# A change to a kernel

A Trainium2 kernel in Tile. Each change is traced through the code before it is run; then its result is given, and at the end why.

## The inputs

From the reference program:

~~~python
D_MODEL = 1024
BATCH = 1
SEQ = 512
DEPTH = 1
DEC_BATCH = 8
DEC_SEQ = 1
PAST_LEN = 4096
PAGE_SIZE = 128
RET_HEADS = 4
RET_DK = 128
RET_DV = 128
GDN_HEADS = 4
GDN_DK = 128
GDN_DV = 128
CONV_W = 4
D_FF = 2816
CHUNK = 64
ROPE_BASE = 10000.0
EPS = 1e-6
RET_QK = RET_HEADS * RET_DK
RET_V = RET_HEADS * RET_DV
GDN_QK = GDN_HEADS * GDN_DK
GDN_V = GDN_HEADS * GDN_DV
CONV_DIM = 2 * GDN_QK + GDN_V
SPLITS = (RET_QK, RET_QK, RET_V, RET_V, CONV_DIM, GDN_V, GDN_HEADS, GDN_HEADS, D_MODEL, D_MODEL)
D_IN = sum(SPLITS)
kernel_name = "hybrid_retention_gdn_macaron_step"
_drawn_inputs = setup_inputs
def setup_inputs(seed: int = 0) -> dict:
    key = jax.random.key(seed)
    ks = iter(jax.random.split(key, 40))
    f32 = jnp.float32
    L = DEPTH
    def nrm(shape, scale):
        return scale * jax.random.normal(next(ks), shape, f32)
    def gain(n):
        return 1.0 + nrm((L, n), 0.02)
    return {
        "x_prompt": nrm((BATCH, SEQ, D_MODEL), 1.0),
        "x_sample": nrm((DEC_BATCH, DEC_SEQ, D_MODEL), 1.0),
        "state_ret": nrm((L, DEC_BATCH, RET_HEADS, RET_DK, RET_DV), 0.1),
        "state_gdn": nrm((L, DEC_BATCH, GDN_HEADS, GDN_DK, GDN_DV), 0.1),
        "state_conv": nrm((L, DEC_BATCH, CONV_W - 1, CONV_DIM), 1.0),
        "ffn1_pre_g": gain(D_MODEL),
        "ffn1_post_g": gain(D_MODEL),
        "ffn1_w_gate": nrm((L, D_MODEL, D_FF), D_MODEL ** -0.5),
        "ffn1_w_up": nrm((L, D_MODEL, D_FF), D_MODEL ** -0.5),
        "ffn1_w_down": nrm((L, D_FF, D_MODEL), D_FF ** -0.5),
        "mix_pre_g": gain(D_MODEL),
        "mix_post_g": gain(D_MODEL),
        "w_in": nrm((L, D_MODEL, D_IN), D_MODEL ** -0.5),
        "ret_norm_g": gain(RET_V),
        "gdn_conv_w": nrm((L, CONV_W, CONV_DIM), CONV_W ** -0.5),
        "gdn_a_log": jnp.log(jax.random.uniform(next(ks), (L, GDN_HEADS), f32, 1.0, 16.0)),
        "gdn_dt_bias": nrm((L, GDN_HEADS), 0.5),
        "gdn_norm_g": gain(GDN_DV),
        "w_ret_branch": nrm((L, RET_V, D_MODEL), RET_V ** -0.5),
        "w_gdn_branch": nrm((L, GDN_V, D_MODEL), GDN_V ** -0.5),
        "w_out": nrm((L, D_MODEL, D_MODEL), D_MODEL ** -0.5),
        "ffn2_pre_g": gain(D_MODEL),
        "ffn2_post_g": gain(D_MODEL),
        "ffn2_w_gate": nrm((L, D_MODEL, D_FF), D_MODEL ** -0.5),
        "ffn2_w_up": nrm((L, D_MODEL, D_FF), D_MODEL ** -0.5),
        "ffn2_w_down": nrm((L, D_FF, D_MODEL), D_FF ** -0.5),
    }
def setup_inputs(seed=0):
    import zlib
    import numpy as np
    out = dict(_drawn_inputs(seed))
    spreads = {}
    factors = {'ffn1_post_g': 3.809,
     'mix_post_g': 10.763,
     'ret_norm_g': 19.582,
     'gdn_norm_g': 25.565,
     'ffn2_pre_g': 17.769,
     'ffn2_post_g': 34.286}
    for name, (base, spread) in spreads.items():
        noise = np.random.default_rng([zlib.crc32(name.encode()), seed]).standard_normal(out[name].shape)
        drawn = base * np.exp(spread * noise) if base else spread * noise
        out[name] = __import__('jax').numpy.asarray(drawn.astype(out[name].dtype))
    for name, factor in factors.items():
        out[name] = (out[name] * factor).astype(out[name].dtype)
    return out
~~~

## The kernel

This version passes the check below. Parts that the changes do not touch are left out, as marked.

~~~python
import numpy as np
import concourse.bass as bass
import concourse.tile as tile
from concourse import mybir
from contextlib import ExitStack
F32 = mybir.dt.float32
F32R = mybir.dt.float32r
AF = mybir.ActivationFunctionType
ALU = mybir.AluOpType
AX = mybir.AxisListType
PSUM = bass.MemoryType.PSUM
DRAM = bass.MemoryType.DRAM
P = 128
D = 1024
KD = D // P
SEQ = 512
DEC = 8
TOK = SEQ + DEC
FF = 2816
KF = FF // P
H = 4
NCH = SEQ // P
CONV_W = 4
PAST = 4096
EPS = 1e-6
DK_SCALE = 128 ** -0.5
HC = TOK // 2
HALVES = ((0, HC), (HC, HC))
BRANCH_HALVES = ((0, 256), (256, TOK - 256))
PIECES, PW = 3, -(-HC // 3)
PIECE_AT = [i * (HC - PW) // (PIECES - 1) for i in range(PIECES)]
KH = KD // 2
PAD = CONV_W - 1
TURN = 48
WARM = 11
RAW_BUFS, SPLIT_BUFS, AHEAD = 2, 9, 2
SUM_LAG = 6
SLOTS = 68
RET_WAIT = 5
PLAIN = {1: 3, 2: 4}
SPLIT_H = (8, 21)
LEAD = 3
GATE_COLS = 72
LATER = {
    ("begin", 0): {2: 2},
    ("decode_gdn", 0): {1: 8, 2: 2},
    ("down_operands", 0): {9: -3},
    ("down_operands", 1): {5: -1},
    ("finish_head", 1): {3: 1},
# ... lines 50 to 86 left out
V_RNORM, V_GNORM, V_CONV, V_ALOG, V_DT = 48, 52, 53, 101, 105
V_COLS = 109
RQ, RK, RV, RG, CQ, CK, CV, GZ, GR, GG, GAB = range(11)
STATES_FROM = (RG, 3)
def proj_order():
    order = [(GAB, 0)]
    for group in ((CK, CQ, CV), (RQ, RK, RV), (RG,), (GZ,)):
        order += [(kind, h) for h in range(H) for kind in group]
    for kind in (GR, GG):
        order += [(kind, m) for m in range(KD)]
    return order
def units():
    out = []
    for f in (1, 2):
        out += [(f"gu{f}", j, 0, 8) for j in range(LEAD if f == 1 else 0, 2 * PLAIN[f])]
        out += [("seven", f, m, i) for m, i in stream(PLAIN[f])]
        for d in range(KD):
            rest = [(f"dn{f}", d, 8, 15), (f"dn{f}", d, 15, 22)]
            if d in (0, KD - 1):
                out += rest + [(f"dn{f}", d, 0, 8)]
            else:
                out += rest
                if d % 2 == 0:
                    out += [("down7", f, d - 1, i) for i in range(7)]
        if f == 1:
            n = len(proj_order()) - 2 * KD
            out += [("win", i, 0, 8) for i in range(n + 2 * KD)]
            out += [("wbr", i, 0, 8) for i in range(KD)]
            out += [("wo", m, 0, 8) for m in range(KD)]
    return out
DOWN7 = ((0, "B11"), (2, "B21"), (4, "T4"), (0, "N"), (1, "T3"), (0, "T1"), (3, "B22"))
SEVEN = ((0, "B11", 0), (2, "T3", 1), (0, "T2", 3), (2, "T4", 4), (1, "B21", 5), (0, "T1", 6), (0, "B22", 9))
def stream(first):
    at = []
    for m in range(first, KF):
        for i, (_, _, place) in enumerate(SEVEN):
            if m == KF - 1 and i == 4:
                place = 6.5
            at.append((7 * m + place, m, i))
    return [(m, i) for _, m, i in sorted(at)]
class Both:
    def __init__(self, a, b):
        self.lists, self.n = (a, b), KF - KD
    def __len__(self):
        a, b = self.lists
        return len(a) + (len(b) if len(a) == self.n else 0)
    def __getitem__(self, k):
        return self.lists[0][k] if k < self.n else self.lists[1][k - self.n]
class Kernel:
    def __init__(self, ctx, tc, a):
        self.tc, self.nc, self.a = tc, tc.nc, a
        nc = tc.nc
        pool = lambda name, **kw: ctx.enter_context(tc.tile_pool(name=name, **kw))
        self.cpool = pool("const", bufs=1)
        self.big = pool("big", bufs=SLOTS)
        self.raw = pool("raw", bufs=RAW_BUFS)
        self.whl = pool("whl", bufs=SPLIT_BUFS)
        self.wk = pool("wk", bufs=2)
        self.sm = pool("small", bufs=8)
        self.ps = pool("ps", bufs=8, space=PSUM)
        self.dram = pool("scratch", bufs=1, space=DRAM)
        self.n = 0
        self.unit_list = units()
        self.group, g, pairs = [], -1, {}
        for u in self.unit_list:
            if u[0] not in ("seven", "down7"):
                g += 1
                self.group.append(g)
                continue
            if u[0:3] not in pairs:
                g += 1
                pairs[u[0:3]] = g
            self.group.append(pairs[u[0:3]])
        self.group.append(g + 1)
        self.first_of = {}
        for j, g in enumerate(self.group):
            self.first_of.setdefault(g, j)
        self.loaded, self.begun = {}, {}
        self.split_done = {}
        self.raw_next = self.split_next = self.use_next = 0
        self.slots_used = 0
        self.freed = []
        self.sums_due = []
        self.hold_sums, self.pairs_upto = False, 0
        self.rooted = False
        self.ahead = 0
        self.tasks = []
        self.spawned = {}
        self.hold = False
        self.leads = 0
        self.now = 0
    def spawn(self, gen):
        key = gen.__name__
        nth = self.spawned.get(key, 0)
        self.spawned[key] = nth + 1
        later = LATER.get((key, nth), {})
        self.tasks.append([self.now + later.get(0, 0), gen, later, 0])
    def tick(self):
        self.now += 1
        self.add_sums()
        self.prefetch()
        for t in list(self.tasks):
            if t[0] <= self.now:
                try:
                    steps = next(t[1])
                    if steps:
                        t[3] += 1
                        steps += t[2].get(t[3], 0)
                    t[0] = self.now + max(steps, 1)
                except StopIteration:
                    self.tasks.remove(t)
    def finish(self):
        while self.tasks:
            self.tick()
    def name(self, s):
        self.n += 1
        return f"{s}_{self.n}"
    def slot(self, name, shape=(P, TOK), dt=F32):
        return self.big.tile(list(shape), dt, tag="b", name=self.name(name))
    def work(self, tag, n):
        bufs = {"t": 2, "s": 2, "u": 3, "v": 1, "q": 2, "c": 1}.get(tag, 1)
        return self.wk.tile([P, n], F32, tag=tag, name=self.name(tag), bufs=bufs)
    def small(self, name, shape):
        return self.sm.tile(list(shape), F32, tag="s", name=self.name(name))
    def const(self, name, shape):
        return self.cpool.tile(list(shape), F32, name=self.name(name))
    def bank(self, name):
        return self.ps.tile([P, 512], F32, tag="p", name=self.name(name))
    def dbank(self, name, n):
        return self.bank(name)[:, 0:n]
    def load_to(self, j):
        nc, a = self.nc, self.a
        while self.raw_next < min(self.group[min(j, len(self.unit_list))] + RAW_BUFS, self.group[-1]):
            u = self.unit_list[self.first_of[self.raw_next]]
            if u[0] == "seven":
                w, m = a[f"gu{u[1]}"], u[2]
                s1, s3, a22 = self.begun.pop((u[1], m), None) or self.begin_pair(u[1], m)
                t = self.raw.tile([P, KD, P], F32, tag="raw", name=self.name("raw"))
                nc.sync.dma_start(out=t, in_=w[2 * m])
                t = [t[:, 0:KH], s3, None, a22, t[:, KH:KD], s1, None]
            elif u[0] == "down7":
                t = []
                for d in (u[2], u[2] + 1):
                    raw = self.raw.tile([P, KD, P], F32, tag="raw", name=self.name("raw"))
                    nc.sync.dma_start(out=raw, in_=a[f"dn{u[1]}"][d, :, 0:KD, :])
                    t += [raw[:, 0:KH], raw[:, KH:KD]]
            else:
                kind, m, k0, k1 = u
                t = self.raw.tile([P, k1 - k0, P], F32, tag="raw", name=self.name("raw"))
# ... lines 236 to 238 left out
    def begin_pair(self, f, m, lag=SUM_LAG):
        dma, w = self.nc.sync.dma_start, self.a[f"gu{f}"]
        s1, s3, a22 = (self.slot(x, (P, KH, P)) for x in ("s1", "s3", "a22"))
        dma(out=s3, in_=w[2 * m, :, 0:KH])
        dma(out=s1, in_=w[2 * m + 1, :, 0:KH])
        dma(out=a22, in_=w[2 * m + 1, :, KH:KD])
        g = self.group[self.unit_list.index(("seven", f, m, 0))]
        self.sums_due.append((self.now + lag, g, s3, w[2 * m + 1, :, 0:KH]))
        self.sums_due.append((self.now + lag, g, s1, w[2 * m + 1, :, KH:KD]))
        return s1, s3, a22
    def add_sums(self, upto=-1):
        while self.sums_due and (self.sums_due[0][0] <= self.now and not self.hold_sums or self.sums_due[0][1] <= upto):
            _, _, out, term = self.sums_due.pop(0)
            self.nc.gpsimd.dma_start(out=out, in_=term, accum_op=ALU.add)
    def cost(self, j):
        return 1 if self.unit_list[j][0] in ("seven", "down7") else 2
    def prefetch(self, force=False, most=9):
        if self.hold and not force:
            return
        free = SPLIT_BUFS + sum(1 for t in self.freed if force or t + 2 <= self.now)
        last = self.split_next + most
        while self.split_next < min(last, len(self.unit_list)):
            j = self.split_next
            seven = self.cost(j) == 1
            if self.unit_list[j][0] == "seven" and (self.hold_sums or j >= self.pairs_upto) and not force:
                break
            ahead = 8 if seven and self.ahead else self.ahead
            ahead += j > 0 and not seven and self.unit_list[j - 1][0] == "down7"
            if self.unit_list[j][0][:2] == "dn" and self.unit_list[j][1] == KD - 1:
                ahead += 2
            if j >= self.use_next + ahead or self.slots_used + self.cost(j) > free:
                break
            if self.unit_list[j][0] == "down7":
                self.split_down7(j)
            elif seven:
                self.split_seven(j)
            else:
                nk = self.unit_list[j][3] - self.unit_list[j][2]
                self.split(j, [slice(0, nk)])
            self.load_to(self.split_next)
    def started(self, j):
        self.split_next += 1
        self.slots_used += self.cost(j)
    def split(self, j, parts):
        if j not in self.split_done:
            self.load_to(j)
            nk = self.unit_list[j][3] - self.unit_list[j][2]
            self.split_done[j] = tuple(self.whl.tile([P, nk, P], F32R, tag="w", name=self.name("w" + t)) for t in ("hi", "lo"))
            self.started(j)
        t = self.loaded[self.group[j]]
        hi, lo = self.split_done[j]
# ... lines 290 to 295 left out
    def split_seven(self, j):
# ... lines 297 to 303 left out
        if i == s2:
            t[s2] = self.slot("s2", (P, KH, P))
            nc.vector.scalar_tensor_tensor(out=t[s2], in0=t[5], scalar=-1.0, in1=t[0], op0=ALU.mult, op1=ALU.subtract)
        w = self.whl.tile([P, 2, KH, P], F32R, tag="w", name=self.name("w7"))
        self.split_done[j] = (w[:, 0], w[:, 1])
        self.started(j)
        nc.scalar.copy(w[:, 0], t[i])
        nc.vector.tensor_tensor(w[:, 1], t[i], w[:, 0].bitcast(F32), ALU.subtract)
        if i == 4:
            t[s4] = self.slot("s4", (P, KH, P))
            nc.vector.tensor_tensor(t[s4], t[4], t[s2], ALU.subtract)
    def split_down7(self, j):
# ... lines 316 to 324 left out
        src = (a11, a12, a22, a11, a21, a22, a12)[i]
        w = self.whl.tile([P, 2, KH, P], F32R, tag="w", name=self.name("w7"))
        self.split_done[j] = (w[:, 0], w[:, 1])
        self.started(j)
        self.nc.scalar.copy(w[:, 0], src)
        tt(w[:, 1], src, w[:, 0].bitcast(F32), ALU.subtract)
    def next_unit(self):
        i = self.use_next
        self.use_next += 1
        self.prefetch()
        while i not in self.split_done:
            self.prefetch(True, 1)
        return self.split_done.pop(i)
    def release(self, n=2):
        self.freed += [self.now] * n
    def passes(self, w, k, xhl, ps, first, last, more=False):
        hi, lo = w
        xh, xl = xhl
        mm = self.nc.tensor.matmul
        ps = ps[0 : hi.shape[2]]
        mm(ps, hi[:, k, :], xh, start=first, stop=False, skip_group_check=more)
        mm(ps, hi[:, k, :], xl, start=False, stop=False, skip_group_check=more)
        mm(ps, lo[:, k, :], xh, start=False, stop=last, skip_group_check=more)
    def product(self, ws, xs, name, release=1, halves=HALVES):
        ps = [self.dbank(name, n) for _, n in halves]
        steps = [(w, i, k) for w, ks in ws for i, k in enumerate(ks)]
        last = len(steps) - 1
        for s, (w, i, k) in enumerate(steps):
            for hf in range(2):
                while len(xs[hf]) <= k:
                    self.tick()
                self.passes(w, i, xs[hf][k], ps[hf], s == 0, s == last)
            if s == last or steps[s + 1][0] is not w:
                self.release(2 * release)
            self.tick()
        return ps
    def staged(self, jobs, size, xs, name, done, by_k):
        count = 0
        steps = [None] * len(jobs)
        for hf in range(2):
            n = HALVES[hf][1]
            ps = [None] * len(jobs)
            order = [(j, s) for j in range(len(jobs)) for s in range(size)]
            if by_k:
                order = [(j, s) for s in range(size) for j in range(len(jobs))]
            for j, s in order:
                if steps[j] is None:
                    steps[j] = [(w, i, k) for w, ks in jobs[j]() for i, k in enumerate(ks)]
                w, i, k = steps[j][s]
                while len(xs[hf]) <= k:
                    self.tick()
                if ps[j] is None:
                    ps[j] = self.dbank(name, n)
                last = s == size - 1
                self.passes(w, i, xs[hf][k], ps[j], s == 0, last)
                if hf and (last or steps[j][s + 1][0] is not w):
                    self.release()
                count += 1
                if count % 2 == 0:
                    self.tick()
                if last:
                    done(j, hf, ps[j])
    def root(self, ps, n, scale, plus=None):
        m = self.small("ms", [P, n])
        if plus is None:
            self.nc.vector.tensor_scalar(m[0:PW], ps[0:PW, 0:n], scale, EPS, ALU.mult, ALU.add)
        else:
            self.nc.vector.scalar_tensor_tensor(out=m[0:PW], in0=ps[0:PW, 0:n], scalar=scale, in1=plus, op0=ALU.mult, op1=ALU.add)
        r = self.small("rs", [P, n])
        self.nc.gpsimd.tensor_tensor(r[0:PW], m[0:PW], self.mhalf[0:PW].to_broadcast([PW, n]), ALU.pow)
        return m, r
    def sums(self, ps, acc, n):
        for c in range(n):
            c0 = c // PIECES * HC + PIECE_AT[c % PIECES]
            self.nc.tensor.matmul(ps[0:PW, c : c + 1], acc[:, c0 : c0 + PW], self.ones[:, 0:1], start=True, stop=True)
    def spread(self, r):
        pb = self.bank("rb")
        for c, c0 in enumerate(PIECE_AT):
            self.nc.tensor.matmul(
                pb[:, c0 : c0 + PW], r[0:PW, c : c + 1].to_broadcast([PW, P]), self.ident[0:PW, 0:PW], start=True, stop=True
            )
        return pb[:, 0:HC]
    def rstd(self, acc, scale, wait, plus, split=False):
        ps = self.bank("ss")
        self.sums(ps, acc, PIECES)
        _, r = self.root(ps, PIECES, scale, plus)
        if split:
            yield 1
            self.prefetch(True, 1)
            wait -= 1
        yield wait
        return self.spread(r)
    def x_tiles(self):
        return [[self.slot("x", (P, 2, HC)) for _ in range(KH)] for _ in range(2)]
    def x_of(self, k, hf):
        if self.x_whole is not None:
            return self.x_whole[k][:, hf * HC : (hf + 1) * HC]
        return self.x[hf][k // 2][:, k % 2]
    def split_x(self, k, hf, gcol):
        nc = self.nc
        c0, n = HALVES[hf]
        x = self.x_of(k, hf)
        g = self.vec[:, gcol + k : gcol + k + 1]
        t = self.slot("xhl", (P, 2, n), F32R)
        hi, lo = t[:, 0], t[:, 1]
        nc.scalar.activation(hi, x, AF.Copy, scale=g)
        nc.vector.scalar_tensor_tensor(out=lo, in0=x, scalar=g, in1=hi.bitcast(F32), op0=ALU.mult, op1=ALU.subtract)
        return hi, lo
    def square_sum(self, acc, src, hf, first, eng):
        nc = self.nc
        n = HALVES[hf][1]
        if first:
            nc.scalar.activation(acc, src, AF.Square)
        else:
            sq = self.work("s", n)
            nc.scalar.activation(sq, src, AF.Square)
            eng.tensor_tensor(acc, acc, sq, ALU.add)
    def square(self, k, hf, eng):
        c0, n = HALVES[hf]
        x, out = self.x_of(k, hf), self.sq[k][:, c0 : c0 + n]
        if eng is self.nc.scalar:
            eng.activation(out, x, AF.Square)
        else:
            eng.tensor_tensor(out, x, x, ALU.mult)
    def pre_rms(self, xs, r, plus):
        nc = self.nc
        self.sq = sq = [self.slot("sq") for _ in range(KD)]
        for hf in range(2):
            for k in range(KD):
                while len(xs[hf]) <= k:
                    yield 0
                self.square(k, hf, nc.scalar)
        for k in range(1, KD):
            nc.vector.tensor_tensor(sq[0], sq[0], sq[k], ALU.add)
        while not self.leads:
            yield 0
        yield 4
        yield from self.inverse_rms(sq[0], r, plus)
    def inverse_rms(self, acc, r, plus, held=False):
        nc = self.nc
        ps = self.bank("ss")
        self.sums(ps, acc, 2 * PIECES)
        m, s = self.root(ps, 2 * PIECES, 1.0 / D)
        if plus is not None:
            nc.vector.tensor_scalar(plus[0:PW], m[0:PW], EPS, None, ALU.mult)
        self.rooted = True
        self.hold = held
        if held:
            self.hold_sums = False
        yield 4
        out = self.wk.tile([P, TOK], F32, tag="rb", name=self.name("rb"), bufs=1)
        for hf, (c0, n) in enumerate(HALVES):
            pb = self.spread(s[:, hf * PIECES : (hf + 1) * PIECES])
            if hf:
                nc.vector.tensor_copy(out[:, c0 : c0 + n], pb)
            else:
                nc.scalar.copy(out[:, c0 : c0 + n], pb)
                if held:
                    yield 1
        for hf, (c0, n) in enumerate(HALVES):
            r[hf] = out[:, c0 : c0 + n]
        self.hold_sums = False
    def post_last(self, pairs, acc, sq, hf, plus):
        nc = self.nc
        tt, mm = nc.vector.tensor_tensor, nc.tensor.matmul
# ... lines 490 to 501 left out
        _, r = self.root(ps, PIECES, 1.0 / D, plus)
        banks = []
        def begin(upto):
            while len(banks) < upto:
                banks.append(self.dbank("xo", HC))
                mm(banks[-1], self.ident, self.x_of(len(banks) - 1, hf), start=True, stop=False, skip_group_check=True)
# ... lines 508 to 533 left out
        c0, n = HALVES[hf]
        cs = slice(c0, c0 + n)
# ... lines 536 to 564 left out
        def add(z, hf, x, y):
            c = self.work("t", HC)
            tt(c, x, y, ALU.add)
            done(z, hf, c)
# ... lines 569 to 594 left out
    def down(self, xin, pieces, gpost, gnext, held, plus=None, plus_next=None, x_from=None, seven=None):
# ... lines 596 to 598 left out
        xs, r = [[], []], [None, None]
# ... lines 600 to 623 left out
        def job():
            ws, k = [], 0
            for cnt in pieces:
                ws.append((self.next_unit(), range(k, k + cnt)))
                k += cnt
            return ws
        def load_x():
            self.x, self.x_whole = self.x_tiles(), None
            for hf in range(2):
                for k in range(0, KD, 2):
                    nc.sync.dma_start(out=self.x[hf][k // 2], in_=x_from[:, hf, k : k + 2])
# ... lines 635 to 640 left out
        if seven:
# ... lines 642 to 648 left out
            for d in range(1, KD - 1, 2):
                self.down_pair(rest, D, lambda z, hf, c: evac(d + z, hf, c), load_x if d == KD - 3 else None)
        self.staged([job] * held, sum(pieces), xin, "dn", lambda j, hf, ps: evac(KD - held + j, hf, ps), False)
        return xs, r
    def first_units(self, xs, name, groups):
        n = sum(len(g) for g in groups)
        ws, banks = [None] * n, [[None, None] for _ in range(n)]
        early = [self.slot("early") for _ in range(n // 2)]
        for hf, (c0, cols) in enumerate(HALVES):
            for group in groups:
                ps = {}
                for k in range(KD):
                    for j in group:
                        if ws[j] is None:
                            ws[j] = self.next_unit()
                        while len(xs[hf]) <= k:
                            self.tick()
                        if j not in ps:
                            ps[j] = self.dbank(name, cols)
                        self.passes(ws[j], k, xs[hf][k], ps[j], k == 0, k == KD - 1)
                    if len(group) > 1 or k % 2:
                        self.tick()
                for j in group:
                    banks[j][hf] = ps[j]
                    if hf:
                        self.release()
                    else:
                        rows = slice(0, ws[j][0].shape[2])
                        banks[j][0] = early[j // 2][rows, j % 2 * HC : j % 2 * HC + cols]
                        self.nc.scalar.copy(banks[j][0], ps[j][rows])
                if hf:
                    self.leads += 1
        return banks
    def begin_pairs(self, f):
        for m in range(PLAIN[f], PLAIN[f] + 2):
            self.begun[f, m] = self.begin_pair(f, m, 24 if f == 1 and m > PLAIN[f] else SUM_LAG)
    def token_factors(self, xs, r, gcol, F, f):
        nc = self.nc
        while len(xs[1]) < KD or f == 2 and not self.rooted:
            yield 0
        if f == 2:
            self.begin_pairs(f)
        tt, stt = nc.vector.tensor_tensor, nc.vector.scalar_tensor_tensor
        for k in range(KH):
            x11, x12, x21, x22 = (self.x_of(z, hf) for z in (k, k + KH) for hf in range(2))
            g1, g2 = (self.vec[:, gcol + z : gcol + z + 1] for z in (k, k + KH))
            ta, tb = self.slot("ta", (P, 2, HC)), self.slot("tb", (P, 2, HC))
            d = self.slot("xd", (P, 2, HC))
            nc.scalar.activation(d[:, 0], x22, AF.Copy, scale=g2)
            tt(d[:, 1], x11, x12, ALU.subtract)
            stt(out=ta[:, 1], in0=x12, scalar=g1, in1=d[:, 0], op0=ALU.mult, op1=ALU.subtract)
            nc.scalar.activation(ta[:, 0], d[:, 1], AF.Copy, scale=g1)
            stt(out=tb[:, 0], in0=x11, scalar=g1, in1=ta[:, 1], op0=ALU.mult, op1=ALU.subtract)
            stt(out=tb[:, 1], in0=x21, scalar=g2, in1=tb[:, 0], op0=ALU.mult, op1=ALU.subtract)
            yield 1
            for t, names in ((ta, ("T1", "T3")), (tb, ("T2", "T4"))):
                hi, lo = self.slot("th", (P, 2, HC), F32R), self.slot("tl", (P, 2, HC), F32R)
                nc.scalar.copy(hi, t)
                tt(lo, t, hi.bitcast(F32), ALU.subtract)
                for z in range(2):
                    F[names[z]].append((hi[:, z], lo[:, z]))
            F["B11"].append(xs[0][k])
            F["B21"].append(xs[0][k + KH])
            F["B22"].append(xs[1][k + KH])
            if f == 1 and not k:
                while not self.rooted:
                    yield 0
            elif f == 1 and k == 1:
                while r[1] is None:
                    yield 0
                yield 2
            elif f == 1 and k == KH - 2:
                self.pairs_upto = 2 * PLAIN[1] - LEAD + 2
            yield 2
        self.pairs_upto = len(self.unit_list)
    def product7(self, table, F, name, banks, i):
        b, tokens = table[i][:2]
        w = self.next_unit()
        new = banks[b] is None
        if new:
            banks[b] = self.dbank(name, HC)
        for k in range(KH):
            while len(F[tokens]) <= k:
                self.tick()
            self.passes(w, k, F[tokens][k], banks[b], new and k == 0, k == KH - 1, not new)
# ... lines 734 to 736 left out
    def ffn(self, plain, xs, r, gpre, gpost, gnext, plus, plus_next, x_from):
# ... lines 738 to 741 left out
        D = {x: [] for x in ("B11", "B21", "B22", "T1", "T3", "N", "T4")}
        F = {x: [] for x in ("B11", "B21", "B22", "T1", "T2", "T3", "T4")}
        def made(m, h):
            if SPLIT_H[0] <= m < SPLIT_H[1]:
                yield 1
                yield from split_h(h)
            else:
                late[m] = h
        def split_h(h):
            hh = self.slot("hh", (P, TOK), F32R)
            hl = self.slot("hl", (P, TOK), F32R)
            nc.scalar.copy(hh, h)
            yield 1
            tt(hl, h, hh.bitcast(F32), ALU.subtract)
            for hf, (c0, n) in enumerate(HALVES):
                rest[hf].append((hh[:, c0 : c0 + n], hl[:, c0 : c0 + n]))
# ... lines 758 to 772 left out
        def pair(m):
            h = self.slot("h")
            v = {}
            banks = [None] * 3
            def at(i):
                a, b, c = banks
                if i == 0:
# ... lines 780 to 802 left out
            def first(t):
                yield 1
                s = self.work("s", HC)
                nc.scalar.activation(s, t, AF.Silu)
                yield 1
                tt(h[:, 0:HC], v["c21"], s, ALU.mult)
            def second(t):
                yield 1
                s = self.work("s", HC)
                nc.scalar.activation(s, t, AF.Silu)
                yield 1
                tt(h[:, HC:TOK], v["c22"], s, ALU.mult)
                yield from made(m, h)
            return banks, at
        self.spawn(self.token_factors(xs, r, gpre, F, 1 if x_from is self.a["xT"] else 2))
        if x_from is self.a["xT"]:
            lead = self.front(xs, r)
            self.spawn(hidden(0, *lead[0:2]))
            half = [None, None]
            def up(j, hf, ps):
                half[hf] = ps
                if hf:
                    self.spawn(hidden(1, lead[2], half))
            self.staged([lambda: [(self.next_unit(), range(KD))]], KD, xs, "u", up, False)
            done = 2
        else:
            lead = self.first_units(xs, "g", ((0, 1), (2, 3)))
            def leads():
                for j in range(0, len(lead), 2):
                    yield from hidden(j // 2, *lead[j : j + 2])
            self.spawn(leads())
            done = 2
        for m in range(done, plain):
            pg = self.product([(self.next_unit(), range(KD))], xs, "g")
            pu = self.product([(self.next_unit(), range(KD))], xs, "u")
            if m < plain - 1:
                self.spawn(hidden(m, pg, pu))
        while r[0] is None or r[1] is None:
            self.tick()
        pairs = {}
        for n, (m, i) in enumerate(stream(plain)):
            if n == 3:
                self.spawn(hidden(plain - 1, pg, pu))
            if m not in pairs:
                pairs[m] = pair(m)
            banks, at = pairs[m]
            self.product7(SEVEN, F, "sv", banks, i)
            at(i)
        def parts(src, name):
            t = self.slot(name, (P, 2, HC), F32R)
            nc.scalar.copy(t[:, 0], src)
            tt(t[:, 1], src, t[:, 0].bitcast(F32), ALU.subtract)
            return t[:, 0], t[:, 1]
        def down_operands():
            while len(rest[1]) < SPLIT_H[1] - SPLIT_H[0] or len(late) < KF - SPLIT_H[1] + SPLIT_H[0]:
                yield 0
            for m in range(SPLIT_H[1], KF):
# ... lines 860 to 887 left out
    def run(self):
        nc, a = self.nc, self.a
        c = self.cpool
        warm = c.tile([P, 1], F32, name="warm")
        nc.gpsimd.memset(warm, 0.0)
        nc.scalar.activation(warm, warm, AF.Silu)
        self.vec = c.tile([P, V_COLS], F32, name="vec")
        nc.sync.dma_start(out=self.vec, in_=a["vec"])
        self.ones = c.tile([P, P], F32, name="ones")
        nc.gpsimd.memset(self.ones, 1.0)
        self.mhalf = c.tile([P, 1], F32, name="mhalf")
# ... lines 899 to 909 left out
        self.cst = c.tile([P, 3, P], F32, name="cst")
# ... lines 911 to 913 left out
        self.gh = c.tile([P, 16], F32, name="gh")
# ... lines 915 to 917 left out
        xs, r = [[], []], [None, None]
        self.front_plus = plus1
        xs, r = self.ffn(PLAIN[1], xs, r, V_G1PRE, self.gh[:, 0:8], V_MPRE, plus1, None, a["xT"])
        x1, x2 = (self.dram.tile([P, 2, KD, HC], F32, name=n) for n in ("x1", "x2"))
        self.spawn(self.keep(x1, xs, r))
        xs, r = self.mixer(xs, r, plus2, x1)
# ... lines 924 to 926 left out
    def keep(self, out, xs, r):
        x = self.x
        while len(xs[1]) < KD or r[1] is None:
            yield 0
        for hf in range(2):
            for k in range(0, KD, 2):
                self.nc.sync.dma_start(out=out[:, hf, k : k + 2], in_=x[hf][k // 2])
                yield 1
    def front(self, xs, r):
# ... lines 936 to 939 left out
        ws = []
        def operands(k):
            x, raw = self.x_whole[k], self.lead_w[k]
            g = self.vec[:, V_G1PRE + k : V_G1PRE + k + 1]
            w = self.whl.tile([P, 2, LEAD * P], F32R, tag="w", name=self.name("wl"))
            hi, lo = self.slot("xh", (P, TOK), F32R), self.slot("xl", (P, TOK), F32R)
            nc.scalar.copy(w[:, 0], raw)
            nc.scalar.activation(hi, x, AF.Copy, scale=g)
            tt(w[:, 1], raw, w[:, 0].bitcast(F32), ALU.subtract)
            stt(out=lo, in0=x, scalar=g, in1=hi.bitcast(F32), op0=ALU.mult, op1=ALU.subtract)
            for hf, (c0, n) in enumerate(HALVES):
                xs[hf].append((hi[:, c0 : c0 + n], lo[:, c0 : c0 + n]))
            ws.append(tuple(w[:, z].rearrange("p (u m) -> p u m", m=P) for z in range(2)))
        def squares(k):
            nonlocal acc
            sq = self.slot("sq")
            nc.scalar.activation(sq, self.x_whole[k], AF.Square)
            if acc is None:
                acc = sq
            else:
                tt(acc, acc, sq, ALU.add)
# ... lines 961 to 968 left out
        def begin():
# ... lines 970 to 974 left out
            hi, lo = (self.whl.tile([P, KD, P], F32R, tag="w", name=self.name("w" + z)) for z in ("hi", "lo"))
# ... lines 976 to 991 left out
    def evac_r(self, out, ps, r, off=0):
        for hf, (c0, n) in enumerate(HALVES):
            self.nc.vector.tensor_tensor(out[:, off + c0 : off + c0 + n], ps[hf], r[hf], ALU.mult)
    def mixer(self, xs, r, plus_next, x_from):
# ... lines 996 to 998 left out
        self.kcol = c.tile([P, H], F32, name="kcol")
# ... lines 1000 to 1017 left out
        self.cprm = c.tile([P, 12, PAD], F32, name="cprm")
        self.rdec = c.tile([P, 3, H, DEC], F32, name="rdec")
        self.rows_of = {}
        self.rdo = c.tile([P, H, DEC], F32, name="rdo")
        self.go, self.ro = [None] * H, [None] * H
        self.ohl, self.oparts, self.sgd = {}, {}, {}
        self.on_dec_r = c.tile([P, H, DEC], F32, name="on_dec_r")
        self.on_dec_g = c.tile([P, H, DEC], F32, name="on_dec_g")
# ... lines 1026 to 1028 left out
        tiles, gate, lead = {}, {}, []
        def project(kind, h):
            if lead:
                ps = lead.pop(0)
            else:
                ps = self.product([(self.next_unit(), range(KD))], xs, "p")
            if (kind, h) == (CK, 1):
                self.spawn(positions())
            if kind == GAB:
                self.spawn(self.gates(self.gate_rows(ps)))
            elif kind in (CQ, CK, CV):
                tiles[kind] = self.conv(ps, kind, h)
                if kind == CV:
                    self.spawn(self.gdn_head(h, tiles[CQ], tiles[CK], tiles[CV]))
                    if h == H - 1:
                        self.spawn(self.decode_gdn())
            elif kind in (RQ, RK):
                tiles[kind] = self.rope(ps, kind, h)
            elif kind == RV:
                v = sl("rv", (P, TOK))
                self.evac_r(v, ps, r)
                nc.gpsimd.tensor_copy(self.rdec[:, 2, h, :], v[:, SEQ:TOK])
                self.spawn(self.ret_head(h, tiles[RQ], tiles[RK], v))
                if h == H - 1:
                    self.spawn(self.ret_rows_out())
            elif kind in (RG, GZ):
                s = sl("sg", (P, TOK))
                self.evac_r(s, ps, r)
                self.spawn(self.finish_head(kind, h, s))
                if (kind, h) == STATES_FROM:
                    self.spawn(self.decode_states())
            else:
                t = sl("gate", (P, TOK))
                self.evac_r(t, ps, r)
                gate[kind, h] = t
                def tanh():
                    yield 2
                    nc.scalar.activation(t, t, AF.Tanh, scale=0.5)
                self.spawn(tanh())
        lead += self.first_units(xs, "p", ((0, 1), (2, 3)))
        while r[0] is None or r[1] is None:
            self.tick()
        for kind, h in proj_order()[: -2 * KD]:
            project(kind, h)
        yx, part = [[], []], []
        done = set()
        def heads(out):
            while any((out, h) not in self.oparts for h in range(H)) or out not in self.dec_done:
                yield 0
            yield from self.finish_decode(out)
            done.add(out)
        self.spawn(heads(RG))
        self.spawn(heads(GZ))
        for g in (GR, GG):
            for m in range(KD):
                project(g, m)
        for out, g in ((RG, GR), (GZ, GG)):
            for m in range(0, KD, 2):
                while out not in done:
                    self.tick()
                ox = [[self.ohl[out, h, hf] for h in range(H)] for hf in range(2)]
                hi, lo = self.next_unit()
                for z in range(2):
                    ks = slice(z * H, (z + 1) * H)
                    ps = self.product([((hi[:, ks, :], lo[:, ks, :]), range(H))], ox, "br", z, BRANCH_HALVES)
                    self.spawn(self.branch(g, m + z, gate.pop((g, m + z)), ps, part, yx))
        return self.down(yx, (8,), self.vec[:, V_MPOST : V_MPOST + 8], V_G2PRE, 3, None, plus_next, x_from)
    def branch(self, g, m, gate, ps, part, yx):
        nc = self.nc
        yield 1
        if g == GR:
            part.append(self.slot("yr", (P, TOK)))
            for hf, (c0, n) in enumerate(BRANCH_HALVES):
                cs = slice(c0, c0 + n)
                nc.vector.scalar_tensor_tensor(
                    out=part[m][:, cs], in0=gate[:, cs], scalar=1.0, in1=ps[hf], op0=ALU.add, op1=ALU.mult
                )
            return
        yh = self.slot("yh", (P, TOK), F32R)
        yl = self.slot("yl", (P, TOK), F32R)
        whole = self.slot("bt")
        ts = []
        for hf, (c0, n) in enumerate(BRANCH_HALVES):
            cs = slice(c0, c0 + n)
            ts.append(whole[:, cs])
            nc.vector.scalar_tensor_tensor(out=ts[hf], in0=gate[:, cs], scalar=1.0, in1=ps[hf], op0=ALU.add, op1=ALU.mult)
            nc.gpsimd.tensor_tensor(ts[hf], ts[hf], part[m][:, cs], ALU.add)
        yield 3
        for hf, (c0, n) in enumerate(BRANCH_HALVES):
            cs = slice(c0, c0 + n)
            t = ts[hf]
            nc.scalar.activation(yh[:, cs], t, AF.Copy, scale=0.5)
            nc.vector.scalar_tensor_tensor(
                out=yl[:, cs], in0=t, scalar=0.5, in1=yh[:, cs].bitcast(F32), op0=ALU.mult, op1=ALU.subtract
            )
        for hf, (c0, n) in enumerate(HALVES):
            yx[hf].append((yh[:, c0 : c0 + n], yl[:, c0 : c0 + n]))
    def tr(self, out, in_):
        p = in_.shape[0]
        self.nc.tensor.transpose(out, in_, self.ident[0:p, 0:p])
    def gate_rows(self, ps):
        rows = self.slot("rows", (P, TOK))
        for hf, (c0, n) in enumerate(HALVES):
            self.nc.vector.tensor_tensor(rows[0:8, c0 : c0 + n], ps[hf][0:8], self.r[hf][0:8], ALU.mult)
        return rows
    def gates(self, rows):
# ... lines 1135 to 1140 left out
        ga = c.tile([P, 5, H], F32, name="ga")
        gb = c.tile([P, 5, H], F32, name="gb")
        nc.gpsimd.memset(ga, 0.0)
        nc.gpsimd.memset(gb, 0.0)
        dt = self.vec[:, V_DT : V_DT + H]
        ptv = pt[:, 0:40].rearrange("p (c g) -> p c g", g=8)
# ... lines 1147 to 1165 left out
        g = c.tile([P, 5, H], F32, name="gg")
# ... lines 1167 to 1170 left out
        beta = c.tile([P, 5, H], F32, name="beta")
# ... lines 1172 to 1185 left out
        self.gcol = c.tile([P, NCH, H], F32, name="gcol")
        nc.vector.tensor_copy(self.gcol, pc[:, 0:16])
        self.dgb = c.tile([P, 2, H, DEC], F32, name="dgb")
        nc.scalar.activation(self.dgb[:, 0], pc[:, 16:48], AF.Exp)
        nc.vector.tensor_copy(self.dgb[:, 1], pc[:, 48:80])
        self.neg_eg = c.tile([P, NCH, H], F32, name="neg_eg")
        nc.scalar.activation(self.neg_eg, self.gcol, AF.Exp)
        nc.vector.tensor_scalar(self.neg_eg, self.neg_eg, -1.0, None, ALU.mult)
        self.ekd = c.tile([P, NCH, H], F32, name="ekd")
# ... lines 1195 to 1223 left out
        for hf, (c0, n) in enumerate(HALVES):
# ... lines 1225 to 1237 left out
    def taps(self, acc, cin, w, later):
        if later:
            yield later
        self.nc.scalar.activation(acc, cin[:, 0:SEQ], AF.Copy, scale=w[:, 0:1])
        for j in range(1, CONV_W):
            self.nc.vector.scalar_tensor_tensor(
                out=acc, in0=cin[:, j : j + SEQ], scalar=w[:, j : j + 1], in1=acc, op0=ALU.mult, op1=ALU.add
            )
        self.spawn(self.silu_later(acc))
    def silu_later(self, t):
        yield 5
        self.nc.scalar.activation(t, t, AF.Silu)
    def rope(self, ps, kind, h):
        nc = self.nc
        out = self.slot("rp", (P, TOK))
        for hf, (c0, n) in enumerate(HALVES):
            t = self.work("u", n)
            o = out[:, c0 : c0 + n]
            nc.vector.tensor_tensor(o, ps[hf], self.cos[:, c0 : c0 + n], ALU.mult)
            nc.vector.tensor_tensor(t[0:64], ps[hf][64:128], self.sin[0:64, c0 : c0 + n], ALU.mult)
            nc.vector.tensor_tensor(t[64:128], ps[hf][0:64], self.sin[64:128, c0 : c0 + n], ALU.mult)
            nc.vector.tensor_tensor(o, o, t, ALU.add)
        nc.gpsimd.tensor_copy(self.rdec[:, 0 if kind == RQ else 1, h, :], out[:, SEQ:TOK])
        return out
    def bc(self, col):
        return col.unsqueeze(2).to_broadcast([P, NCH, P])
    def transposed(self, src):
        pt = self.bank("tr")
        for i in range(NCH):
            self.tr(pt[:, i * P : (i + 1) * P], src[:, i * P : (i + 1) * P])
        return pt
# ... lines 1269 to 1324 left out
    def gdn_head(self, h, q, k, v):
# ... lines 1326 to 1362 left out
        AT = sl("AT", (P, NCH, P))
# ... lines 1364 to 1387 left out
        TT = out[0]
# ... lines 1389 to 1393 left out
        U = AT
        S = sl("S", (P, NCH, P))
# ... lines 1396 to 1437 left out
    def inverse(self, AT, out, eng):
        nc, a = self.nc, self.a
        sl = self.slot
        NB = P // 32
        s1 = self.dram.tile([NB, NCH, 32, 32], F32, tag="s1", name=self.name("s1"), bufs=2)
# ... lines 1443 to 1446 left out
        L = [sl("L", (P, 16, 32)) for _ in range(2)]
# ... lines 1448 to 1466 left out
        s2 = self.dram.tile([NB, NCH, 32, 32], F32, tag="s2", name=self.name("s2"), bufs=2)
# ... lines 1468 to 1473 left out
        TT = sl("TT", (P, NCH, P))
# ... lines 1475 to 1518 left out
    def finish_head(self, kind, h, sg):
# ... lines 1520 to 1522 left out
        sgd = self.cpool.tile([P, DEC], F32, name=self.name("sgd"))
# ... lines 1524 to 1531 left out
        hi = self.slot("oh", (P, TOK), F32R)
        lo = self.slot("ol", (P, TOK), F32R)
# ... lines 1534 to 1539 left out
        for hf, (c0, n) in enumerate(BRANCH_HALVES):
            self.ohl[kind, h, hf] = (hi[:, c0 : c0 + n], lo[:, c0 : c0 + n])
    def column_sums(self, src, n):
        ps = self.bank("cs")
        self.nc.tensor.matmul(ps[:, 0:n], self.ones, src, start=True, stop=True)
        return ps[:, 0:n]
# ... lines 1546 to 1558 left out
    def row_scratch(self, cols, n, name):
        nc = self.nc
        rows = self.slot(name, (n, P))
        pt = self.bank("tr64")
        self.tr(pt[0:n, 0:P], cols)
        nc.vector.tensor_copy(rows, pt[0:n, 0:P])
        yield 10
        d = self.dram.tile([n * P], F32, name=self.name(name))
        nc.sync.dma_start(out=d.rearrange("(r e) -> r e", e=P), in_=rows)
        yield 6
        return d
    def state_tile(self, src, h, b0, rows):
        nc = self.nc
        s = self.slot("sd", (P, 4, P))
        nc.sync.dma_start(out=s, in_=src[:, h, b0 : b0 + 4, :])
        out = [s]
        for r0 in rows[1:]:
            t = self.slot("rb", (P, 4, P))
            nc.sync.dma_start(
                out=t.rearrange("p b e -> p (b e)"), in_=rows[0][r0 * P : (r0 + 4) * P].unsqueeze(0).to_broadcast([P, 4 * P])
            )
            out.append(t)
        return out
    def state_dot(self, out, s, rows, to):
        nc = self.nc
        nc.vector.tensor_tensor(to, s, rows, ALU.mult)
        yield 3
        for b in range(4):
            j = self.work("s", P)
            nc.scalar.activation(j, to[:, b, :], AF.Copy, accum_out=out[:, b : b + 1])
    def state_add(self, s, krow, col, out):
        for b in range(4):
            self.nc.vector.scalar_tensor_tensor(
                out=s[:, b, :], in0=krow[:, b, :], scalar=col[:, b : b + 1], in1=s[:, b, :], op0=ALU.mult, op1=ALU.add
            )
            if b % 2:
                yield 1
        self.nc.gpsimd.dma_start(out=out, in_=s)
    def ret_rows_out(self):
        nc, c = self.nc, self.cpool
        yield 1
        both = c.tile([P, 2, H, DEC], F32, name="rqk")
        nc.vector.tensor_copy(both[:, 0], self.rdec[:, 0])
        nc.vector.tensor_scalar(both[:, 1], self.rdec[:, 1], DK_SCALE, None, ALU.mult)
        yield 8
        self.rows_of[RG] = yield from self.row_scratch(both.rearrange("p t h b -> p (t h b)"), 64, "rrow")
    def decode_states(self):
# ... lines 1606 to 1610 left out
        o = c.tile([P, H, DEC], F32, name="gdo")
        u = c.tile([P, H, DEC], F32, name="gu")
        def tile_of(i):
            kind, src = ((RG, "sret"), (GZ, "sgdn"))[i // 8]
            i %= 8
            return self.state_tile(self.a[src], i // 2, i % 2 * 4, (self.rows_of[kind], 4 * i, 32 + 4 * i))
# ... lines 1617 to 1646 left out
        sq = self.small("gosq", [P, H, DEC])
# ... lines 1648 to 1659 left out
        sq = self.small("rsq", [P, 32])
# ... lines 1661 to 1666 left out
    def decode_gdn(self):
# ... lines 1668 to 1683 left out
        sq = self.small("gsq", [P, 64])
# ... lines 1685 to 1688 left out
        kq = c.tile([P, 2, H, DEC], F32, name="gkq")
# ... lines 1690 to 1696 left out
        on = self.on_dec_r if kind == RG else self.on_dec_g
# ... lines 1698 to 1715 left out
    def col_tiles(w):
        return w.reshape(w.shape[0] // P, P, w.shape[1] // P, P).transpose(2, 1, 0, 3)
# ... lines 1718 to 1767 left out
OUTS = {
# ... lines 1769 to 1776 left out
def kernel(**inputs):
# ... lines 1778 to 1782 left out
    for k, v in arrays.items():
        a[k] = nc.dram_tensor(f"{k}_in", v.shape, mybir.dt.from_np(v.dtype), kind="ExternalInput").ap()
    for k, s in OUTS.items():
        a[k] = nc.dram_tensor(f"{k}_out", s, F32, kind="ExternalOutput").ap()
# ... lines 1787 to 1803 left out
~~~

## The check

Each version is built for the chip and then run in the instruction-level simulator with its race detector on. The run must end, and the outputs must be finite and agree with the reference within bounds. A version can fail by a data race, a semaphore race, a deadlock, NaN or inf, wrong values, a read of memory that it has not written, or a refusal by the build. The simulator fills memory that was never written with NaN and refuses most reads of bytes that still belong to an earlier tile. Tile gives a tile its slot at its first write; tiles of one tag take their slots in the order in which the code first writes them, while other ready work may be reordered; a deadlock over slots is found when the kernel is built.

## Change 1, to the kernel above

~~~diff
--- before.py
+++ after.py
@@ -40,6 +40,7 @@
 PLAIN = {1: 3, 2: 4}
 SPLIT_H = (8, 21)
 LEAD = 3
+EARLY = 8
 GATE_COLS = 72
 LATER = {
     ("begin", 0): {2: 2},
@@ -98,7 +99,7 @@
 def units():
     out = []
     for f in (1, 2):
-        out += [(f"gu{f}", j, 0, 8) for j in range(LEAD if f == 1 else 0, 2 * PLAIN[f])]
+        out += [(f"gu{f}", j, 0, 8) for j in range(LEAD if f == 1 else EARLY, 2 * PLAIN[f])]
         out += [("seven", f, m, i) for m, i in stream(PLAIN[f])]
         for d in range(KD):
             rest = [(f"dn{f}", d, 8, 15), (f"dn{f}", d, 15, 22)]
@@ -132,6 +133,11 @@
         return len(a) + (len(b) if len(a) == self.n else 0)
     def __getitem__(self, k):
         return self.lists[0][k] if k < self.n else self.lists[1][k - self.n]
+class Parts:
+    def __init__(self, tiles):
+        self.tiles, self.shape = tiles, (P, KD, P)
+    def __getitem__(self, at):
+        return self.tiles[at[1] // KH][at[0], at[1] % KH, at[2]]
 class Kernel:
     def __init__(self, ctx, tc, a):
         self.tc, self.nc, self.a = tc, tc.nc, a
@@ -162,6 +168,7 @@
         for j, g in enumerate(self.group):
             self.first_of.setdefault(g, j)
         self.loaded, self.begun = {}, {}
+        self.early, self.take_early = [], False
         self.split_done = {}
         self.raw_next = self.split_next = self.use_next = 0
         self.slots_used = 0
@@ -328,15 +335,38 @@
         self.started(j)
         self.nc.scalar.copy(w[:, 0], src)
         tt(w[:, 1], src, w[:, 0].bitcast(F32), ALU.subtract)
+    def early_units(self):
+        nc = self.nc
+        raws = []
+        for m in range(EARLY + 1):
+            if m < EARLY:
+                raws.append([self.slot("er", (P, KH, P)) for _ in range(2)])
+                for z in range(2):
+                    nc.sync.dma_start(out=raws[m][z], in_=self.a["gu2"][m, :, z * KH : (z + 1) * KH, :])
+            if m:
+                his, los = [], []
+                for t in raws[m - 1]:
+                    hi, lo = self.slot("eh", (P, KH, P), F32R), t.bitcast(F32R)
+                    nc.scalar.copy(hi, t)
+                    nc.vector.tensor_tensor(lo, t, hi.bitcast(F32), ALU.subtract)
+                    his.append(hi)
+                    los.append(lo)
+                    yield 4
+                self.early.append((Parts(his), Parts(los)))
+            yield 5
     def next_unit(self):
+        if self.take_early and self.early:
+            self.prefetch()
+            return self.early.pop(0)
         i = self.use_next
         self.use_next += 1
         self.prefetch()
         while i not in self.split_done:
             self.prefetch(True, 1)
         return self.split_done.pop(i)
-    def release(self, n=2):
-        self.freed += [self.now] * n
+    def release(self, n=2, w=None):
+        if w is None or not isinstance(w[0], Parts):
+            self.freed += [self.now] * n
     def passes(self, w, k, xhl, ps, first, last, more=False):
         hi, lo = w
         xh, xl = xhl
@@ -355,7 +385,7 @@
                     self.tick()
                 self.passes(w, i, xs[hf][k], ps[hf], s == 0, s == last)
             if s == last or steps[s + 1][0] is not w:
-                self.release(2 * release)
+                self.release(2 * release, w)
             self.tick()
         return ps
     def staged(self, jobs, size, xs, name, done, by_k):
@@ -671,7 +701,7 @@
                 for j in group:
                     banks[j][hf] = ps[j]
                     if hf:
-                        self.release()
+                        self.release(2, ws[j])
                     else:
                         rows = slice(0, ws[j][0].shape[2])
                         banks[j][0] = early[j // 2][rows, j % 2 * HC : j % 2 * HC + cols]
@@ -826,6 +856,7 @@
             self.staged([lambda: [(self.next_unit(), range(KD))]], KD, xs, "u", up, False)
             done = 2
         else:
+            self.take_early = True
             lead = self.first_units(xs, "g", ((0, 1), (2, 3)))
             def leads():
                 for j in range(0, len(lead), 2):
@@ -1083,6 +1114,8 @@
             for m in range(KD):
                 project(g, m)
         for out, g in ((RG, GR), (GZ, GG)):
+            if out == GZ:
+                self.spawn(self.early_units())
             for m in range(0, KD, 2):
                 while out not in done:
                     self.tick()
@@ -1112,8 +1145,9 @@
             cs = slice(c0, c0 + n)
             ts.append(whole[:, cs])
             nc.vector.scalar_tensor_tensor(out=ts[hf], in0=gate[:, cs], scalar=1.0, in1=ps[hf], op0=ALU.add, op1=ALU.mult)
-            nc.gpsimd.tensor_tensor(ts[hf], ts[hf], part[m][:, cs], ALU.add)
-        yield 3
+            eng = nc.vector if m == KD - 1 else nc.gpsimd
+            eng.tensor_tensor(ts[hf], ts[hf], part[m][:, cs], ALU.add)
+        yield 3 if m < KD - 1 else 2
         for hf, (c0, n) in enumerate(BRANCH_HALVES):
             cs = slice(c0, c0 + n)
             t = ts[hf]
~~~

### Trace

1. The diff, hunk by hunk.
 - `EARLY = 8` is added, and `units()` starts `gu2` at 8.
 - `Parts` indexes two `[P, KH, P]` tiles as one `[P, KD, P]` weight.
 - `self.early` and `self.take_early` are initialised.
 - `early_units` adds DMAs from `gu2`, ScalarE copies and VectorE subtracts in big-pool tag "b".
 - `next_unit` serves the early list first, and `release` skips `Parts`; `product` and `first_units` pass the weight.
 - `ffn` sets the flag for f = 2.
 - `mixer` spawns the generator before the GZ branch.
 - `branch` moves the last add to VectorE and yields 2.

2. The unit count. With `PLAIN[2] = 4`, `range(8, 8)` is empty, so no `gu2` unit remains in the list. `first_units` takes 4, and the loop `for m in range(2, 4)` takes two per trip, 4 more. That makes 8, equal to `EARLY`. The ninth `next_unit` finds `self.early` empty and takes the first "seven" unit, as `stream(4)` expects. The count agrees.

3. Does `Parts` reach the right bytes? `hi[:, k, :]` gives `at = (:, k, :)`. For k = 0 it is tile 0 row 0, for k = 3 tile 0 row 3, for k = 4 tile 1 row 0, for k = 7 tile 1 row 3. The DMA fills tile z from `z * KH : (z + 1) * KH`. `hi.shape[2]` is 128. The mapping closes.

4. Are the operands legal? `lo = t.bitcast(F32R)` overwrites `t` in place. The ScalarE copy to `hi` reads `t` first, and the subtract reads and writes the same elements at identical addresses, so no shifted overlap arises. Tile tracks the read-then-write order on one tile. The matmul reads `hi` and `lo` as F32R, each last written through an F32R view, as `whl` tiles are. Both inputs start at partition 0, so the Trainium skill's warning on differing start quadrants in its VectorE page does not apply.

5. Can `self.early` be empty when first asked? Trip m = 0 yields 5; each later trip yields 4 + 4 + 5 = 13. Unit 0 is appended near tick 13, unit 7 near 5 + 13·7 + 8 = 104. After the spawn come 8 GZ products of 4 ticks (32), then the `wo` work: 5 products of 8 plus a staged 3·8·2/2 = 24, about 96 if the omitted lines use `product` for the first five. `first_units` needs units 0 and 1 then, 2 and 3 some 8 ticks on, and unit 7 more than 40 ticks on. The supply stays ahead.

6. The branch edit. `eng = nc.vector` on SBUF `ts[hf]` and `part[m]` is legal, both starting at partition 0. With `yield 2` the code emits the split one tick sooner; the semaphores for the read of `t` come from Tile. Each element is still added before it is read. This closes.

7. `load_to` with the shortened list. It loads while `raw_next < group[j] + RAW_BUFS`. After the last `wo` is split, `split_next` is the first seven unit of f = 2, so groups of m = 4 and m = 5 load during the mixer's `down`. At that moment `begun` has no (2, 4): `begin_pairs(2)` runs only in `token_factors`, after `xs[1]` is full. So `or self.begin_pair(...)` runs, writing 6 slots early. Later `begin_pairs(2)` builds the same two pairs again, and nothing pops them. Are values harmed? The consumed set is the first one, with its own two entries per pair in `sums_due`; the second set is only written. Values stay right, and the cost is slots: 6 earlier than before, and up to 6 more for a while.

8. Can "b" hold this? The pool has 68 slots. Each early unit takes 2 raw (later `lo`) and 2 `hi` tiles, 32 in all, none releasable before its matmuls in ffn 2. Count live tiles by program order near the end of the mixer's `down`, at about tick 96. `yh` and `yl` are 16, read through the last staged half 1. `load_x` makes `x_tiles`: 2·4 = 8. Early weights by then: 8 units' raw (16) plus 7 units' `hi` (14), 30. The pairs of step 7 are 6. Sum: 16 + 8 + 30 + 6 = 60. The outputs of `down` must also wait for the post norm; where `evac` keeps them is left out, but eight `TOK`-wide results take 8 slots if held in this pool, giving 68. Any `xhl` of half 0 formed in that window comes on top, as does a squares tile.

9. The next peak, in `token_factors` around the end of half 1 of `first_units`. `xhl` is 16 (12 needed by F, the rest till group (2, 3) passes k = 3). T1 to T4 grow to 4 tiles per k, 16. Units 2 to 7 hold 24 until half 1 ends. `early` holds 2. The consumed pairs hold 6, and the second pairs' s1 and s3 hold 4 until `SUM_LAG`. `ta`, `tb`, `d` add 3. `x` holds 8 falling as factors and any `keep` finish. At the third k, with T at 12 after it and if units 2 to 7 were all still held: about 14 + 12 + 24 + 2 + 10 + 3 + 5 = 70. This depends on where `rooted` falls, in part left out.

10. Would an excess only wait? A tile gets a slot at its first write, in code order within the tag. If every live slot's last reader comes later in code, and that reader lies behind tiles of the same tag, nothing frees one. For step 9 the blocked tile is a T operand or temporary, while early weights 4 to 7 are freed by `product` calls later in code. Those matmuls follow `first_units` on TensorE and do not themselves read the T tiles, yet their order with the hidden tiles of tag "b" matters. In step 8 the blocked tile may be an `xhl`, which ffn 2's matmuls need before any early unit is released; that closes a cycle.

11. The "w" accounting. `Parts` units never raise `slots_used`, and `release` skips them, so SPLIT_BUFS counts stay balanced. PSUM banks keep the same sequence. No new semaphore is written by hand.

12. Weighing. Values, indices, operands and unit order all close. The riskiest new access is the first write of the 32 early tiles plus the prematurely begun pairs in a 68-slot tag: printed tiles give 60 before the `down` results and the new `xhl`, and the rest lies in omitted lines. No line printed bounds it. The forecast is a slot cycle found at build, with a pass close behind since the omitted lines could hold fewer tiles.

Verdict before the run: it deadlocks (chance of passing: 45 in 100).

### Result

The version deadlocked.

~~~text
DeadlockException: Deadlock detected!
Tile sq_1987_11592 (needed by I-11682, InstActivation from kernel.py::476) is waiting for a slot of tag 'b' of pool 'big' (bufs=68); all of that tag's slots are held by a22_1933_11305, a22_1947_11385, eh_1826_10705, eh_1835_10751, eh_1854_10851, eh_1860_10891, eh_1876_10984, eh_1887_11032, eh_1896_11110, eh_1913_11170, eh_1924_11248, eh_1925_11275, eh_1939_11361, eh_1954_11421, eh_1963_11496, eh_1970_11537, eh_2004_11676, er_1819_10662, er_1820_10663, er_1824_10701, er_1825_10702, er_1852_10847, er_1853_10848, er_1874_10980, er_1875_10981, er_1894_11106, er_1895_11107, er_1922_11244, er_1923_1 [cut]
If the tiles on a line above must be live at the same time, raise bufs= for their tag or give some of them another tag.
  line 1821, in kernel: with tile.TileContext(nc) as tc, ExitStack() as ctx:
~~~

## Trying a fix

Steps 7 and 8 found it: `sq_1987` needs a 68th-plus slot of tag "b", while the list, cut at `er_1923`, shows fifteen `eh` tiles, twelve `er` tiles and `a22_1933` and `a22_1947` of the pairs begun prematurely. `EARLY = 8` causes both; four units would feed `first_units`.

~~~diff
--- before.py
+++ after.py
@@ -41,5 +41,5 @@
 SPLIT_H = (8, 21)
 LEAD = 3
-EARLY = 8
+EARLY = 4
 GATE_COLS = 72
 LATER = {
~~~

Four early units hold 16 slots instead of up to 32, and `gu2` units 4 to 7 return to the list, so the six tiles of the two pairs likely wait for `begin_pairs`. That leaves about 22 slots more at the blocked square. `first_units` takes exactly the four early units, and the two later trips take four listed ones. The risk is a second peak among `xhl`, T operands and squares, whose full count rests on left-out lines. Chance of passing: 77 in 100.

The patched version was refused by the build.

~~~text
DOES NOT COMPILE: [INTERNAL_ERROR] [NCC_INLA001] Unhandled exception with message: === BIR verification failed ===
Reason: Instruction output is consumed by FP32r matmult I-11622 but is not rounded to FP32r
Instruction: I-10664
Opcode: DMACopy
Instruction Source: (DMACopy: I-10664)Source Kernel "kernel:"File "kernel.py",line 345
Output index: 0
Argument AP:
Access Pattern: [[512,128],[1,512]]
Offset: 0
Memory Location: {er_1819_10662}@SB<0,54624>(128x2048)#Internal DebugInfo: <er_1819_10662||[128, 4, 128]>
[cut]
~~~

### A second try, on top of the first

The build now reaches code checks, so the slot deadlock of the first try is gone and a second fault that it hid shows. The message names `er_1819_10662`: its output from the DMA I-10664 at line 345 is consumed by the FP32r matmul I-11622 without rounding to FP32r. `early_units` allocates the `er` tile as F32, fills it by `dma_start`, then sets `lo = t.bitcast(F32R)` and writes the remainder over it. The last write does go through the F32R view, but the same tile keeps the unrounded DMA write as another producer, and the verifier refuses that; step 4 accepted the reuse. A repair can give `lo` a tile that only rounding instructions write, as the `whl` operands have. The printed `hi` tile already meets this, since only the ScalarE copy writes it.

~~~diff
--- before.py
+++ after.py
@@ -347,5 +347,5 @@
                 his, los = [], []
                 for t in raws[m - 1]:
-                    hi, lo = self.slot("eh", (P, KH, P), F32R), t.bitcast(F32R)
+                    hi, lo = (self.slot(x, (P, KH, P), F32R) for x in ("eh", "el"))
                     nc.scalar.copy(hi, t)
                     nc.vector.tensor_tensor(lo, t, hi.bitcast(F32), ALU.subtract)
~~~

Only the subtract now writes `lo`, into an F32R tile, so no DMA output reaches an FP32r matmul. The `er` tiles are free after their subtract. Sixteen slots hold the four split units, plus at most four `er` tiles while they are made, and those are gone before ffn 2. Values and unit order stay the same. What remains is a race that the refused build had not yet reached, or a slot peak from the added `el` tiles, which seems less likely than a pass. Chance of passing: 82 in 100.

The patched version passed the check.

The run confirms both edits only together, and not on a chip. They cure both faults and give up half of the preload: `gu2` units 4 to 7 return to the list. The first cause writes "a 68th-plus slot", but all 68 are held. The pairs' delay was a guess at left-out lines. `next_unit` still has no guard where `self.early` is empty too soon, and `begin_pairs` has none against groups already loaded; the pass does not show that another schedule would be safe from either.

## Why change 1 failed

A prefetched tile that shares a tag with the operands of its last matmul must leave slots for them and for the tiles of that tag first written before them, as many as are live at the same time, since Tile keeps the order of first writes. `first_units` frees an early weight only after half 1, whose `xhl` tiles are first written later. Before the change these weights lay in `whl`, apart from tag "b", and the listed `gu2` units stood between `load_to` and the pairs.

The second rule is the build's: a DMA from a kernel input such as `gu2` that writes a tile which an FP32r matmul consumes must round to FP32r. A bitcast of a tile filled by such a DMA through its F32 view does not meet it, whatever is written over it later. The listed units kept the raw tile and the rounded operands apart.

On a chip. The build stops while the instructions are being ordered, so no program exists and nothing reaches a chip.

The trace in hindsight. The forecast of a deadlock was right. Step 8 decided it, with step 7 for the pairs and step 10 for the cycle; the blocked tile was the squares tile that step 8 mentions last, not the `xhl` of step 10's example. Step 8's total of 60 rested partly on a left-out line, the `load_x` call for the mixer, and its 68 also on the storage of the `down` results.

Step 4 is false where it accepts `lo = t.bitcast(F32R)`: the later refusal shows that the tile's DMA write counts as an unrounded output. Step 12 repeats this in saying that the operands close. The deadlock hid it, so the verdict does not rest on it.

Step 9 is false where it lets four `xhl` tiles go when group (2, 3) passes k = 3. The `product` calls for m = 2 and m = 3 still read `xs` at every k of both halves, so the 14 in its sum should be 16. Its total of 70 is not shown by any run. The patched version passed, but how close it comes to 68 slots is not printed.

To carry over. When weights are prefetched into a shared slot tag, add up the tiles held until their last matmul, including loads that a shortened unit list pulls forward, and check whether that matmul needs a tile first written later in the same tag. Give an FP32r operand a tile of its own that only rounding instructions write.
